# A change to a kernel

A Trainium2 kernel in raw Bass. Each change is traced through the code before it is run; then its result is given, and at the end why.

## The inputs

From the reference program:

~~~python
D_MODEL = 1024
BATCH = 1
SEQ = 512
DEPTH = 1
CHUNK = 64
Q_BLOCK = 128
ROPE_THETA = 500000.0
NORM_EPS = 1e-6
A_HEADS = 8
A_HEAD_DIM = 64
IDX_HEADS = 8
IDX_DIM = 64
TOPK_KEYS = 256
B_HEADS = 4
B_QK_DIM = 64
B_V_DIM = 2 * B_QK_DIM
ROT_DIM = A_HEAD_DIM // 4
N_EXPERTS = 32
TOP_EXPERTS = 4
D_EXPERT = 1024
SWIGLU_LIMIT = 7.0
SWIGLU_ALPHA = 1.702
MOE_BLOCK = 128
SPLITS = (A_HEADS * A_HEAD_DIM,
          A_HEAD_DIM,
          A_HEAD_DIM,
          IDX_HEADS * IDX_DIM,
          IDX_DIM,
          IDX_HEADS,
          B_HEADS * 2 * B_QK_DIM,
          B_HEADS * 2 * B_QK_DIM,
          B_HEADS * B_V_DIM)
D_IN = sum(SPLITS)
SPLIT_OFFSETS = np.cumsum(SPLITS)[:-1].tolist()
D_MIX = A_HEADS * A_HEAD_DIM + B_HEADS * B_V_DIM
kernel_name = 'hybrid_dsa_diffattn_moe_block'
_drawn_inputs = setup_inputs
def setup_inputs(seed: int = 0) -> dict:
    key = jax.random.key(seed)
    ks = jax.random.split(key, 24)
    f32 = jnp.float32
    L = DEPTH
    nrm = lambda k, shape, scale: jax.random.normal(k, shape, f32) * scale
    gain = lambda k, shape: 1.0 + 0.02 * jax.random.normal(k, shape, f32)
    x = jax.random.normal(ks[0], (BATCH, SEQ, D_MODEL), f32)
    offsets = jax.random.randint(ks[1], (BATCH, 1), 0, 4096) * CHUNK
    positions = (offsets + jnp.arange(SEQ)[None, :]).astype(jnp.int32)
    return {
        'x': x,
        'positions': positions,
        'g_attn': gain(ks[2], (L, D_MODEL)),
        'w_in': nrm(ks[3], (L, D_MODEL, D_IN), D_MODEL ** -0.5),
        'g_qa': gain(ks[4], (L, A_HEAD_DIM)),
        'g_ka': gain(ks[5], (L, A_HEAD_DIM)),
        'g_idx_k': gain(ks[6], (L, IDX_DIM)),
        'lambda_q1': nrm(ks[7], (L, B_QK_DIM), 0.1),
        'lambda_k1': nrm(ks[8], (L, B_QK_DIM), 0.1),
        'lambda_q2': nrm(ks[9], (L, B_QK_DIM), 0.1),
        'lambda_k2': nrm(ks[10], (L, B_QK_DIM), 0.1),
        'g_qb': gain(ks[11], (L, B_QK_DIM)),
        'g_kb': gain(ks[12], (L, B_QK_DIM)),
        'g_subln': gain(ks[13], (L, B_V_DIM)),
        'w_o': nrm(ks[14], (L, D_MIX, D_MODEL), D_MIX ** -0.5),
        'g_ffn': gain(ks[15], (L, D_MODEL)),
        'w_router': nrm(ks[16], (L, D_MODEL, N_EXPERTS), D_MODEL ** -0.5),
        'b_router': nrm(ks[17], (L, N_EXPERTS), 0.01),
        'w_gu': nrm(ks[18], (L, N_EXPERTS, D_MODEL, 2 * D_EXPERT), D_MODEL ** -0.5),
        'b_gu': nrm(ks[19], (L, N_EXPERTS, 2 * D_EXPERT), 0.02),
        'w_down': nrm(ks[20], (L, N_EXPERTS, D_EXPERT, D_MODEL), D_EXPERT ** -0.5),
        'b_down': nrm(ks[21], (L, N_EXPERTS, D_MODEL), 0.02),
    }
def setup_inputs(seed=0):
    import zlib
    import numpy as np
    out = dict(_drawn_inputs(seed))
    spreads = {}
    factors = {'g_qa': 4.275,
     'g_ka': 6.712,
     'lambda_k2': 12.84,
     'b_gu': 5.723,
     'b_down': 6.583,
     'b_router': 3.193,
     'g_kb': 2.79}
    for name, (base, spread) in spreads.items():
        noise = np.random.default_rng([zlib.crc32(name.encode()), seed]).standard_normal(out[name].shape)
        drawn = base * np.exp(spread * noise) if base else spread * noise
        out[name] = __import__('jax').numpy.asarray(drawn.astype(out[name].dtype))
    for name, factor in factors.items():
        out[name] = (out[name] * factor).astype(out[name].dtype)
    return out
~~~

## The kernel

This version passes the check below. Parts that the changes do not touch are left out, as marked.

~~~python
import math
from contextlib import ExitStack
import numpy as np
import concourse.bass as bass
from concourse import mybir
ALU = mybir.AluOpType
ACT = mybir.ActivationFunctionType
AX = mybir.AxisListType
F32 = mybir.dt.float32
F32R = mybir.dt.float32r
BF16 = mybir.dt.bfloat16
I32 = mybir.dt.int32
U32 = mybir.dt.uint32
P = 128
SEQ, D = 512, 1024
T = SEQ // P
KD = D // P
# ... lines 18 to 20 left out
HA, HI, HB, HD = 8, 8, 4, 64
# ... lines 22 to 24 left out
E, TOPE, DE = 32, 4, 1024
LIMIT, ALPHA = 7.0, 1.702
LAM_INIT = 0.8 - 0.6 * math.exp(0.0)
FAR = 2 ** 14
# ... lines 29 to 40 left out
WIDTH = [sum(n for _, n in c[1]) for c in CHUNKS] + [512, 512]
ITEMS = [(c, t) for c in range(len(CHUNKS)) for t in range(T) if not (CHUNKS[c][0] == "iq" and t == 0)]
# ... lines 43 to 131 left out
def number(kinds, count=lambda st: 1):
    at, out = 0, {}
    for st in PLAN:
        if st[0] in kinds:
# ... lines 136 to 146 left out
SCORE = number(("iscore", "score"))
PROD = number(("turn_p",))
HEADED = [u for u in range(len(ITEMS)) if has_heads(u)]
NORMED = [u for u in HEADED if CHUNKS[ITEMS[u][0]][0] != "iq"]
N_TOPK_SCORES = HI * (T - 1)
NG, ND = KD, KD // 2
NCH = NG + ND
# ... lines 154 to 159 stand in the diff
          w_gu, b_gu, w_down, b_down, out):
    with ExitStack() as ctx:
        at = {"free": 16512}
        def place(name, shape, dt, offset=None):
            size = int(np.prod(shape[1:])) * mybir.dt.size(dt)
            size = -(-size // 32) * 32
            if offset is None:
                offset = at["free"]
                at["free"] += size
            return nc.alloc_sbuf_tensor_at(name, shape, dt, offset=offset).ap()
        def sem(name):
            return ctx.enter_context(nc.semaphore(name))
        base = at["free"]
        W0 = place("W0", [P, 2, KD, 512], F32R)
        QA = place("QA", [P, HA, SEQ], F32R)
        W1 = place("W1", [P, 2, KD, 512], F32R)
        HT = place("HT", [P, 2, KD, SEQ], F32R)
        QB = place("QB", [P, 2 * HB, SEQ], F32R)
# ... lines 178 to 180 left out
        VB = place("VB", [P, T, 512], F32)
# ... lines 182 to 187 stand in the diff
        kept = at["free"]
        xs = place("xs", [P, T, D], F32, offset=base + 32768)
        squares = place("squares", [P, T, D], F32, offset=base + 49152)
        KB = W0
        IQ = QB
# ... lines 193 to 202 left out
        whl = place("whl", [P, HL, 2, 2048], F32R, offset=base + 49152)
# ... lines 204 to 211 stand in the diff
        xg1 = place("xg1", [P, D], F32, offset=o_qb + 45056)
        ysb = place("ysb", [P, D], F32, offset=o_qb + 50176)
        xg0 = place("xg0", [P, D], F32, offset=o_qb + 54272)
        xg = [xg0, xg1]
        oh = place("oh", [P, 2, T, P], BF16, offset=o_qb + 82944)
# ... lines 217 to 224 stand in the diff
        gden = place("gden", [P, T, E], F32, offset=o_qb + 62464)
        kef = place("kef", [P, T, E], F32, offset=o_qb + 62976)
        ident = place("ident", [P, P], F32)
# ... lines 228 to 260 left out
        iota = place("iota", [P, P], F32)
# ... lines 262 to 270 stand in the diff
        passed = place("passed", [P, 2 * E], U32)
# ... lines 272 to 278 stand in the diff
        GU, DN, TP = 0, 4, 6
# ... lines 280 to 288 left out
        dve_step = sem("dve_step")
# ... lines 290 to 311 left out
        score_ps = sem("score_ps")
# ... lines 313 to 328 left out
        x1_root = sem("x1_root")
# ... lines 330 to 335 left out
        picked = sem("picked")
# ... lines 337 to 342 stand in the diff
        chunk_hi = sem("chunk_hi")
        chunk_lo = sem("chunk_lo")
        chunk_used = sem("chunk_used")
        slots_ok = sem("slots_ok")
        pick_ok = sem("pick_ok")
        idx_ps = sem("idx_ps")
        idx_ok = sem("idx_ok")
        gates_ok = sem("gates_ok")
        gate_ps = sem("gate_ps")
# ... lines 352 to 359 stand in the diff
        xT_hi = sem("xT_hi")
# ... lines 361 to 369 left out
        yrow_ok = sem("yrow_ok")
        scattered = sem("scattered")
        round_step = sem("round_step")
        def rows_of(t):
            return slice(t * P, (t + 1) * P)
# ... lines 375 to 390 left out
        def split_w_lo(eng, m):
# ... lines 392 to 394 left out
            eng.tensor_tensor(b[:, 1], piece(m), b[:, 0].bitcast(F32), ALU.subtract).then_inc(w_lo, 1)
# ... lines 396 to 418 left out
        def wait_raw(eng, u):
            v = u - 4
            if v >= 0 and has_heads(v):
                eng.wait_ge(heads_lo, HEADED.index(v) + 1)
        def wait_stack(eng, u):
            k = HEADED.index(u)
            last = k - 1 if is_key(u) or (k and is_key(HEADED[k - 1])) else k - 2
# ... lines 426 to 428 left out
        def turned_heads(u, j):
            t = ITEMS[u][1]
            cols = rows_of(t)
# ... lines 432 to 438 left out
            dst = {"iq": IQ, "aq": QA, "bq": QB}[name]
# ... lines 440 to 465 left out
        def is0(r):
            return isinstance(r, int) and r == 0
        def after(eng, s, value):
            if not (isinstance(value, int) and value <= 0):
                eng.wait_ge(s, value)
# ... lines 471 to 474 left out
        def chunks():
            for i in range(E + 1):
                for c in range(NG if i < E else 0):
                    yield i, c
                for c in range(NG, NCH if i else NG):
# ... lines 480 to 482 left out
        def chunk_src(e, c):
            if c < NG:
                return w_gu[0, e, c * P:(c + 1) * P, :]
            return w_down[0, e].rearrange("(q j p) n -> q p j n", q=ND, j=2)[c - NG]
        def slot_ps(j):
# ... lines 488 to 493 stand in the diff
            after(eng, chunk_lo, PER_ROUND * r + n - RAW + 1)
            eng.dma_start(w if c < NG else w.rearrange("p (j n) -> p j n", j=2), chunk_src(e, c)) \
               .then_inc(landed[n % RAW], 16)
        def split_hi(act, r, e, c):
            n = chunk_no(e, c)
            act.wait_ge(landed[n % RAW], 16 * (PER_ROUND // RAW * r + n // RAW + 1))
            after(act, chunk_used, PER_ROUND * r + n - HL + 1)
            act.activation(whl[:, n % HL, 0, :], wraw[n % RAW], ACT.Copy).then_inc(chunk_hi, 1)
        def split_lo(eng, r, e, c):
            n = chunk_no(e, c)
            eng.wait_ge(chunk_hi, done(r, e, c))
            eng.tensor_tensor(whl[:, n % HL, 1, :], wraw[n % RAW], whl[:, n % HL, 0, :].bitcast(F32),
                              ALU.subtract).then_inc(chunk_lo, 1)
# ... lines 507 to 514 left out
        def _(sp):
            for t in range(T):
                sp.dma_start(xs[:, t, :], x[0, rows_of(t), :]).then_inc(x_in[t], 16)
            for m in range(4 * (WO + 2)):
# ... lines 519 to 528 left out
                if m == 3:
                    for dst, row in small:
                        sp.dma_start(dst, row, allow_slow_non_contiguous=True).then_inc(small_in, 16)
# ... lines 532 to 534 left out
            for t in range(T):
                if t >= 1:
                    sp.wait_ge(logit_ps, t)
                if t == T - 1:
                    sp.wait_ge(score_ps, SCORE["all"])
                    for h in range(2):
                        sp.dma_start(bg_raw[E * h:E * h + E, 0:2 * DE], b_gu[0]).then_inc(bg_in, 16)
                        sp.dma_start(bg_raw[E * h:E * h + E, 2 * DE:3 * DE], b_down[0]).then_inc(bg_in, 16)
                sp.dma_start(xres, x[0, rows_of(t), :]).then_inc(xres_in, 16)
# ... lines 544 to 547 left out
                sp.dma_start(out[0, rows_of(t), :], x1).then_inc(rows_out, 16)
                sp.wait_ge(h2_ok, t + 1)
                sp.dma_start(hd[rows_of(t), :], h2).then_inc(rows_out, 16)
# ... lines 551 to 559 left out
        def _(pool):
            steps = [0]
            def link(ins):
                steps[0] += 1
                ins.then_inc(pool_step, 1)
                pool.wait_ge(pool_step, steps[0])
            link(pool.memset(ident, 0.0))
            link(pool.affine_select(out=ident, in_=ident, compare_op=ALU.not_equal, fill=1.0, base=0,
                                    pattern=[[-1, P]], channel_multiplier=1))
            link(pool.tensor_copy(identb, ident))
# ... lines 570 to 575 left out
            link(pool.affine_select(out=tri, in_=ones, compare_op=ALU.is_gt, fill=0.0, base=0,
                                    pattern=[[1, P]], channel_multiplier=-1))
# ... lines 578 to 586 stand in the diff
            link(pool.affine_select(out=pick, in_=pick, compare_op=ALU.not_equal, fill=1.0, base=-E,
                                    pattern=[[-1, E + 1]], channel_multiplier=1))
# ... lines 589 to 591 left out
            for st in PLAN:
# ... lines 593 to 596 left out
                elif st[0] == "norm" and st[1] in NORMED:
                    u = st[1]
                    _, view = heads_of(u)
                    pool.wait_ge(scaled, NORMED.index(u) + 1)
                    pool.tensor_tensor(view, view, gain_of(u), ALU.mult).then_inc(gained, 1)
                elif st[0] == "sums" and st[1] in NORMED:
                    u = st[1]
                    n, _ = heads_of(u)
                    k = NORMED.index(u)
# ... lines 606 to 612 left out
                elif st[0] == "mix_norm":
                    pool.wait_ge(yroot, st[1] + 1)
                    link(pool.tensor_tensor(yB, yB, rstd[:, 4, 0:HB].unsqueeze(2)
# ... lines 616 to 621 stand in the diff
            pool.wait_ge(logit_ok, T)
            pool.memset(xg[0], 0.0).then_inc(xg_clear, 1)
# ... lines 624 to 628 left out
            def gather(r, j):
                pool.wait_ge(idx_ok, E * r + j + 1)
                after(pool, xT_ps, 2 * E * r + 2 * max(j - 1, 0))
                if not is0(r):
                    pool.tensor_tensor(passed[:, j:j + 1], zero, zero, ALU.add).then_inc(passed_ok, 1)
# ... lines 634 to 656 stand in the diff
        def _(act):
            act.dma_start(gcol, g_attn[0].rearrange("(k p) -> p k", p=P), allow_slow_non_contiguous=True) \
# ... lines 659 to 663 left out
            for st in PLAN:
# ... lines 665 to 687 left out
                elif kind == "proj":
# ... lines 689 to 692 left out
                    dst = raw[:, u % 4, 0:n] if has_heads(u) else VB[:, ITEMS[u][1], :]
# ... lines 694 to 697 left out
                elif kind == "split_heads":
# ... lines 699 to 707 left out
                    else:
                        act.activation(stk[:, k % 2, 0:n, 0:HD], view, ACT.Copy).then_inc(heads_hi, 1)
                elif kind == "turn_heads":
                    u = st[1]
                    if name_of(u) == "bq":
                        act.wait_ge(score_ps, N_TOPK_SCORES)
                    if name_of(u) == "bk":
                        act.wait_ge(projected, ITEM_NO[(WO - 2, T - 1)] + 1)
                    for j in range(turns_in(st)):
                        g = TURN[st] + j
                        act.wait_ge(turned, g + 1)
                        dst = turned_heads(u, j)[1]
# ... lines 720 to 722 left out
                        act.activation(dst, src, ACT.Copy).then_inc(turn_read[g % 2], 1)
                elif kind == "iscore":
                    v, w = SCORE[st], keys_of(st[1])
                    act.wait_ge(score_ps, v + 1)
# ... lines 727 to 774 left out
                elif kind == "turn_y":
                    t = st[1]
                    for j in range(2):
# ... lines 778 to 781 left out
                        act.activation(yT[:, 0, 4 * j:4 * j + 4, :],
                                       tbank(g).rearrange("p (k n) -> p k n", k=4), ACT.Copy) \
                           .then_inc(hi_ok, 1)
                elif kind == "setup":
                    act.wait_ge(angles, 1)
                    act.activation(sinr[:, :, HALF:ROT], ang, ACT.Sin).then_inc(sines, 1)
                    act.activation(cosr[:, :, 0:HALF], cyc, ACT.Sin).then_inc(sines, 1)
# ... lines 789 to 794 stand in the diff
                    act.wait_ge(acc_ps, T)
# ... lines 796 to 800 left out
                elif kind == "turn_h2":
# ... lines 802 to 807 left out
                    act.activation(h2T[:, 4 * j:4 * j + 4, :], tbank(g + j)
                                   .rearrange("p (k n) -> p k n", k=4), ACT.Copy).then_inc(turn_read[0], 1)
# ... lines 810 to 812 left out
            def slots(r, j):
                if is0(r) and j == 0:
# ... lines 815 to 817 left out
                after(act, gate_ps, E * r + j - 1 if j or not is0(r) else 0)
                after(act, slots_ok, E * r + j)
# ... lines 820 to 822 left out
                act.wait_ge(ohd_ok, E * r + j + 1)
# ... lines 824 to 833 stand in the diff
                    act.wait_ge(xT_ps, 2 * E * r + 2 * j + b + 1)
                    act.activation(xT[:, 0, 4 * b:4 * b + 4, :],
                                   ps[:, TP + b, :].rearrange("p (k n) -> p k n", k=4), ACT.Copy) \
                       .then_inc(xT_hi, 1)
            def turn_a_hi(r, e):
                after(act, chunk_used, PER_ROUND * r if e == 0 else done(r, e - 1, NCH - 1))
                for b in range(2):
                    act.wait_ge(aT_ps, 2 * E * r + 2 * e + b + 1)
                    act.activation(aT[:, 0, 4 * b:4 * b + 4, :],
                                   ps[:, TP + b, :].rearrange("p (k n) -> p k n", k=4), ACT.Copy) \
                       .then_inc(aT_hi, 1)
            def sigmoid(r, e):
                act.wait_ge(chunk_used, done(r, e, NG - 1))
                after(act, act_ok, E * r + e)
                act.activation(acts[:, 0, :].rearrange("p (a n) -> p a n", a=2), ps[:, GU:GU + 2, :], ACT.Sigmoid,
                               scale=ALPHA).then_inc(sig_ok, 1)
# ... lines 850 to 869 stand in the diff
                        pick_gu(r, 1)
                sigmoid(r, 0)
                turn_x_hi(r, 1)
                for i in range(1, E):
                    for c in range(NG):
# ... lines 875 to 880 left out
                            slots(r, i + 2)
# ... lines 882 to 889 stand in the diff
                    if i + 1 < E:
                        turn_x_hi(r, i + 1)
                    split_hi(act, r, i - 1, NCH - 1)
# ... lines 893 to 899 stand in the diff
            more_rounds(act, act_round)
        @block.vector
        def _(dve):
            steps = [0]
            def link(ins):
                steps[0] += 1
                ins.then_inc(dve_step, 1)
                dve.wait_ge(dve_step, steps[0])
            dve.wait_ge(x_sum, T)
            dve.tensor_scalar(ss[:, 4, 0:T], ss[:, 3, 0:T], 1.0 / D, EPS, ALU.mult, ALU.add).then_inc(x_mean, 1)
            for st in PLAN:
                kind = st[0]
                if kind == "turn_h":
                    k, g = st[1], TURN[st]
                    dve.wait_ge(hi_ok, SPLIT[st] + 1)
                    dve.scalar_tensor_tensor(out=HT[:, 1, k, :], in0=tbank(g), scalar=gcol[:, k:k + 1],
                                             in1=HT[:, 0, k, :].bitcast(F32), op0=ALU.mult,
                                             op1=ALU.subtract).then_inc(turn_read[g % 2], 1)
# ... lines 918 to 921 left out
                elif kind == "sums":
# ... lines 923 to 929 left out
                    if u in NORMED:
# ... lines 931 to 938 left out
                        dve.tensor_scalar(ss[:, k % 4, 0:n], ss[:, k % 4, 0:n], 1.0 / HD, EPS, ALU.mult,
                                          ALU.add).then_inc(summed, 1)
# ... lines 941 to 947 left out
                elif kind == "rope":
# ... lines 949 to 951 left out
                    if u in NORMED:
                        dve.wait_ge(gained, NORMED.index(u) + 1)
# ... lines 954 to 964 left out
                elif kind == "split_heads":
# ... lines 966 to 969 left out
                    if is_key(u):
                        for half_ in range(2):
                            cols = slice(half_ * HD, (half_ + 1) * HD)
# ... lines 973 to 979 left out
                elif kind == "iscore":
                    _, t, h = st
                    v, w = SCORE[st], keys_of(t)
                    dst = work[:, t - 1, 0:w]
# ... lines 984 to 1004 left out
                elif kind == "score":
                    n, v = st[1], SCORE[st]
                    t, j = n // 16, n % 16
                    dve.wait_ge(score_ps, v + 1)
# ... lines 1009 to 1024 left out
                elif kind == "mix_b":
# ... lines 1026 to 1028 left out
                    dve.tensor_scalar(ss[:, 4, 0:HB], ss[:, 4, 0:HB], 1.0 / (2 * HD), EPS, ALU.mult,
                                      ALU.add).then_inc(yss, 1)
# ... lines 1031 to 1046 left out
                elif kind == "setup":
# ... lines 1048 to 1052 left out
                    for scale in (2.0 ** 15, 1.0):
                        link(dve.tensor_scalar(cyc, ang, 1.0 / (2 * math.pi * scale), ROUND_BY, ALU.mult, ALU.add))
                        link(dve.tensor_scalar(cyc, cyc, ROUND_BY, None, ALU.subtract))
                        for part in TWO_PI:
                            link(dve.scalar_tensor_tensor(out=ang, in0=cyc, scalar=-part * scale, in1=ang,
                                                          op0=ALU.mult, op1=ALU.add))
                    link(dve.tensor_scalar(ang, ang, PI_BELOW, -PI_BELOW, ALU.min, ALU.max))
                    link(dve.scalar_tensor_tensor(out=cyc, in0=ang, scalar=-1.0, in1=ang, op0=ALU.mult, op1=ALU.max))
                    dve.tensor_scalar(cyc, cyc, -1.0, math.pi / 2, ALU.mult, ALU.add).then_inc(angles, 1)
                    link(dve.tensor_tensor(lamv[:, 0:2, :], lamv[:, 0:2, :], lamv[:, 2:4, :], ALU.mult))
                    dve.tensor_reduce(lams[:, 2:4], lamv[:, 0:2, :], AX.X, ALU.add).then_inc(lam_in, 1)
# ... lines 1064 to 1066 left out
                    link(dve.tensor_tensor(lams[:, 4:5], lams[:, 1:2], lams[:, 0:1], ALU.subtract))
                    link(dve.tensor_scalar(lams[:, 4:5], lams[:, 4:5], -LAM_INIT, None, ALU.add))
                    dve.wait_ge(sines, 2)
                    dve.tensor_scalar(sinr[:, :, 0:HALF], sinr[:, :, HALF:ROT], -1.0, None, ALU.mult)
# ... lines 1071 to 1077 stand in the diff
                                      ALU.subtract).then_inc(bg_ok, 1)
                elif kind == "post":
# ... lines 1080 to 1084 left out
                    dve.tensor_tensor(x1.rearrange("p (a n) -> p a n", a=2), ps[:, ACC:ACC + 2, :],
                                      xres.rearrange("p (a n) -> p a n", a=2), ALU.add).then_inc(x1_ok, 1)
# ... lines 1087 to 1091 left out
                elif kind == "post_norm":
                    t = st[1]
                    dve.wait_ge(x1_root, t + 1)
# ... lines 1095 to 1104 left out
                elif kind == "route":
# ... lines 1106 to 1109 left out
                    dve.tensor_tensor(lg[:, t, :], ps[:, ACC, 0:E], brt, ALU.add).then_inc(logit_ok, 1)
# ... lines 1111 to 1113 left out
            dve.tensor_tensor(gate, top8[:, :, 0:TOPE], top8[:, :, 0:1].to_broadcast([P, T, TOPE]),
                              ALU.subtract).then_inc(gates_in, 1)
# ... lines 1116 to 1124 left out
            link(dve.scalar_tensor_tensor(out=kef, in0=ps[:, TP + 1, 0:T * E].rearrange("p (t e) -> p t e", t=T),
                                          scalar=1.0, in1=selm, op0=ALU.add, op1=ALU.mult))
            link(dve.tensor_scalar(rank[:, :, 0:E], kef, -1.0, None, ALU.add))
            link(dve.tensor_reduce(cmax, ps[:, TP + 1, T * E:(T + 1) * E], AX.X, ALU.max))
            dve.tensor_copy(cnt, cmax).then_inc(routed, 1)
            def spread_gates():
                dve.wait_ge(gates_exp, 1)
                link(dve.tensor_reduce(gsum, gate, AX.X, ALU.add))
                link(dve.reciprocal(gsum, gsum))
                link(dve.tensor_tensor(gate, gate, gsum.unsqueeze(2).to_broadcast([P, T, TOPE]), ALU.mult))
                link(dve.tensor_tensor(onek.rearrange("p t k e -> p (t k) e"),
                                       one.rearrange("p t k e -> p (t k) e"),
# ... lines 1137 to 1142 stand in the diff
                        ins.then_inc(gates_ok, 1)
                    else:
# ... lines 1145 to 1156 stand in the diff
                    dve.wait_ge(xT_hi, 2 * E * r + 2 * j + b + 1)
                    dve.tensor_tensor(xT[:, 1, 4 * b:4 * b + 4, :],
# ... lines 1159 to 1164 stand in the diff
                    dve.tensor_tensor(aT[:, 1, 4 * b:4 * b + 4, :],
                                      ps[:, TP + b, :].rearrange("p (k n) -> p k n", k=4),
                                      aT[:, 0, 4 * b:4 * b + 4, :].bitcast(F32), ALU.subtract) \
                       .then_inc(aT_lo, 1)
            def lin(r, e):
                dve.wait_ge(chunk_used, done(r, e, NG - 1))
                dve.tensor_scalar(acts[:, 1, :].rearrange("p (a n) -> p a n", a=2), ps[:, GU + 2:GU + 4, :],
                                  LIMIT + 1.0, 1.0 - LIMIT, ALU.min, ALU.max).then_inc(lin_ok, 1)
            def activate(r, e):
# ... lines 1174 to 1178 left out
                after(dve, aT_ps, 2 * E * r + 2 * e)
                dve.scalar_tensor_tensor(out=acts[:, 2, :].rearrange("p (a n) -> p a n", a=2),
                                         in0=ps[:, GU:GU + 2, :], scalar=LIMIT,
                                         in1=acts[:, 1, :].rearrange("p (a n) -> p a n", a=2),
                                         op0=ALU.min, op1=ALU.mult).then_inc(act_ok, 1)
# ... lines 1184 to 1190 stand in the diff
                if is0(r):
# ... lines 1192 to 1194 left out
                if is0(r):
                    dve.wait_ge(chunk_lo, 2)
                    split_lo(dve, 0, 0, 2)
# ... lines 1198 to 1203 stand in the diff
                turn_x_lo(r, 1)
                activate(r, 0)
                for i in range(1, E):
                    for c in range(NG):
# ... lines 1208 to 1210 left out
                    for c in range(NG, NCH - 1):
                        split_lo(dve, r, i - 1, c)
                        if c == NG + 1 and i + 2 < E:
# ... lines 1214 to 1226 left out
        def _(pe):
# ... lines 1228 to 1239 left out
            for st in PLAN:
# ... lines 1241 to 1243 left out
                elif kind == "proj":
# ... lines 1245 to 1250 left out
                    dst = ps[:, ACC + u % 2, 0:WIDTH[c]]
# ... lines 1252 to 1257 left out
                elif kind == "turn_heads":
                    u = st[1]
                    pe.wait_ge(heads_lo, HEADED.index(u) + 1)
                    for j in range(turns_in(st)):
                        turn(TURN[st] + j, [s_.bitcast(F32) for s_ in turned_heads(u, j)[0]])
                elif kind == "iscore":
# ... lines 1264 to 1269 left out
                    dst = ps[:, S_BANK + v % 2, 0:w]
                    pe.matmul(dst, IQ[:, h, rows_of(t)], KAI[:, 0, 0, 0:w], start=True, stop=False)
                    pe.matmul(dst, IQ[:, h, rows_of(t)], KAI[:, 0, 1, 0:w], start=False, stop=True) \
                      .then_inc(score_ps, 1)
                elif kind == "score":
# ... lines 1275 to 1280 left out
                    dst = ps[:, S_BANK + v % 2, 0:w]
# ... lines 1282 to 1292 left out
                    pe.matmul(dst, q, keys[1], start=False, stop=True).then_inc(score_ps, 1)
# ... lines 1294 to 1300 left out
                elif kind == "values":
# ... lines 1302 to 1309 left out
                    for b in range(t + 1):
                        if which == "B":
                            dst, val = ps[:, OB, h * P:(h + 1) * P], VB[:, b, h * P:(h + 1) * P]
                        else:
                            dst, val = ps[:, OA, h * HD:(h + 1) * HD], VA[:, b, :]
# ... lines 1315 to 1347 left out
            for t in range(T):
                dst = ps[:, TP + 1, t * E:(t + 1) * E]
                for b in range(t):
                    pe.matmul(dst, ones, selb[:, b, :], start=(b == 0), stop=False)
                pe.matmul(dst, tri, selb[:, t, :], start=(t == 0), stop=True)
            for b in range(T):
                ins = pe.matmul(ps[:, TP + 1, T * E:(T + 1) * E], ones, selb[:, b, :], start=(b == 0),
                                stop=(b == T - 1))
            ins.then_inc(rank_ps, 1)
            def find(r, j):
# ... lines 1358 to 1372 stand in the diff
                pe.wait_ge(gslot_ok, E * r + min(j + 2, E))
                after(pe, aT_lo, 2 * E * r + 2 * max(j - 1, 0))
                pe.wait_ge(gathered[j % 2], 16 * (E // 2 * r + j // 2 + 1))
                for b in range(2):
                    for k in range(4):
                        ins = pe.transpose(ps[:, TP + b, k * P:(k + 1) * P],
                                           xg[j % 2][:, (4 * b + k) * P:(4 * b + k + 1) * P], ident)
                    ins.then_inc(xT_ps, 1)
            def turn_a(r, e):
                pe.wait_ge(act_ok, E * r + e + 1)
                for b in range(2):
                    for k in range(4):
# ... lines 1385 to 1390 stand in the diff
                w = whl[:, chunk_no(e, c) % HL].rearrange("p s (j n) -> p s j n", j=nj)
                last = c in (NG - 1, NCH - 1)
                for j in range(nj):
# ... lines 1394 to 1400 stand in the diff
                pe.wait_ge(pick_ok, E * r + i + 1)
                after(pe, act_ok, E * r + i)
                for q, bank in enumerate(banks):
                    ins = pe.matmul(bank, sel_gu, bgs[:, 512 * q:512 * q + 512], start=True, stop=False)
                ins.then_inc(bias_mm, 1)
                pe.wait_ge(xT_lo, 2 * E * r + 2 * i + 2)
                for c in range(NG):
# ... lines 1408 to 1425 stand in the diff
                    chunk_products(r, e, c, [[aT[:, a, k + j, :] for j in range(2)] for a in range(2)], banks)
            def pe_round(r):
                if is0(r):
# ... lines 1429 to 1432 left out
                find(r, 0)
                find(r, 1)
                find_gates(r, 0)
                find_gates(r, 1)
                if is0(r):
# ... lines 1438 to 1469 left out
~~~

## The check

Each version is built for the chip and then run in the instruction-level simulator with its race detector on. The run must end, and the outputs must be finite and agree with the reference within bounds. A version can fail by a data race, a semaphore race, a deadlock, NaN or inf, wrong values, a read of memory that it has not written, or a refusal by the build. The simulator fills memory that was never written with NaN and refuses most reads of bytes that still belong to an earlier tile.

## Change 1, to the kernel above

~~~diff
--- before.py
+++ after.py
@@ -154,6 +154,7 @@
 PER_ROUND = NCH * E
 RAW, HL = 8, 4
 SIG_TOP = 1.0 / (1.0 + math.exp(-ALPHA * LIMIT))
+DENSE_AT = [(0, 3), (0, 5), (0, 7), (1, 1)]
 ROUNDS = SEQ // P
 def build(nc, x, positions, g_attn, w_in, g_qa, g_ka, g_idx_k, lambda_q1, lambda_k1,
           lambda_q2, lambda_k2, g_qb, g_kb, g_subln, w_o, g_ffn, w_router, b_router,
@@ -182,6 +183,7 @@
         VA = place("VA", [P, T, HD], F32)
         raw = place("raw", [P, 4, 512], F32)
         sq = place("sq", [P, 2, 512], F32)
+        o_work = at["free"]
         work = place("work", [P, T - 1, SEQ], F32)
         rel = place("rel", [P, 2, SEQ], F32)
         maskA = place("maskA", [P, T, SEQ], BF16)
@@ -204,8 +206,8 @@
         o_qb = base + 49152 + 65536
         wraw = [place(f"wraw{s}", [P, 2048], F32, offset=base + 8192 * s if s < 6 else o_qb + 66560 + 8192 * (s - 6))
                 for s in range(RAW)]
-        bgs = place("bgs", [2 * E, 3072], F32R, offset=o_qb)
-        bg_raw = place("bg_raw", [2 * E, 3072], F32, offset=o_qb + 12288)
+        bgs = place("bgs", [P, 3072], F32R, offset=o_qb)
+        bg_raw = place("bg_raw", [P, 3072], F32, offset=o_qb + 12288)
         aT = place("aT", [P, 2, KD, P], F32R, offset=o_qb + 16384)
         xT = place("xT", [P, 2, KD, P], F32R, offset=o_qb + 24576)
         acts = place("acts", [P, 3, 1024], F32, offset=o_qb + 32768)
@@ -217,8 +219,9 @@
         rank = place("rank", [P, T, E + 1], F32, offset=o_qb + 63488)
         selm = place("selm", [P, T, E], F32, offset=o_qb + 64032)
         selb = place("selb", [P, T, E], BF16, offset=o_qb + 64544)
-        sel_gu = place("sel_gu", [2 * E, P], F32R, offset=o_qb + 64800)
-        sel_dn = place("sel_dn", [2 * E, P], F32R, offset=o_qb + 65312)
+        sel_gu = place("sel_gu", [P, P], F32R, offset=o_qb + 64800)
+        gdup = place("gdup", [P, T, 2, E], F32, offset=o_work)
+        gT = place("gT", [2 * E, 2, T * P], F32R, offset=o_work + 1024)
         at["free"] = kept
         one = place("one", [P, T, TOPE, E], F32, offset=o_qb + 58368)
         onek = place("onek", [P, T, TOPE, E], F32, offset=o_qb + 60416)
@@ -262,9 +265,7 @@
         tri = place("tri", [P, P], BF16)
         ones = place("ones", [P, P], BF16)
         tokf = place("tokf", [P, 1], F32)
-        tok1 = place("tok1", [P, T], BF16)
-        tokg = place("tokg", [P, T, E + 1, 3], BF16)
-        tok128 = place("tok128", [P, T], BF16)
+        tokg = place("tokg", [P, T, E + 1, 5], BF16)
         idx = place("idx", [P, E], U32)
         gslot = place("gslot", [P, E + 1], F32)
         zero = place("zero", [P, 1], U32)
@@ -272,7 +273,7 @@
         ohd = place("ohd", [P, T, P], BF16)
         cmax = place("cmax", [P, 1], F32)
         cnt = place("cnt", [P, 1], I32)
-        pick = place("pick", [2 * E, E + 1], F32)
+        pick = place("pick", [P, E + 1], F32)
         assert at["free"] <= nc.sbuf_usable_end, at["free"]
         ps = ctx.enter_context(nc.psum_tensor("ps", [P, 8, 512], F32))
         S_BANK, TP_BANK, ACC, OB, OA = 0, 2, 4, 6, 7
@@ -337,6 +338,7 @@
         rank_ps = sem("rank_ps")
         routed = sem("routed")
         bg_in = sem("bg_in")
+        bg_zero = sem("bg_zero")
         bg_hi = sem("bg_hi")
         bg_ok = sem("bg_ok")
         landed = [sem(f"landed{s}") for s in range(RAW)]
@@ -352,8 +354,11 @@
         gslot_ok = sem("gslot_ok")
         ohd_ok = sem("ohd_ok")
         passed_ok = sem("passed_ok")
-        sel_ok = sem("sel_ok")
-        down_bias_mm = sem("down_bias_mm")
+        gdup_ok = sem("gdup_ok")
+        gT_ps = sem("gT_ps")
+        gT_hi = sem("gT_hi")
+        gT_lo = sem("gT_lo")
+        dense_ps = sem("dense_ps")
         xg_clear = sem("xg_clear")
         gathered = [sem("gathered0"), sem("gathered1")]
         xT_ps = sem("xT_ps")
@@ -488,6 +493,7 @@
             return ps[:, GU if j == 1 else TP + 1, 0:1]
         def gates_ps(j):
             return ps[:, GU + 1 if j == 1 else TP, 0:3]
+        found_ps = ps[:, TP, 0:5]
         def load_chunk(eng, r, e, c):
             n = chunk_no(e, c)
             w = wraw[n % RAW]
@@ -578,9 +584,9 @@
             link(pool.iota(tokf, pattern=[[0, 1]], base=0, channel_multiplier=1,
                            allow_small_or_imprecise_dtypes=True))
             link(pool.memset(tokg, 0.0))
-            link(pool.tensor_copy(tok1, tokf.to_broadcast([P, T])))
+            link(pool.tensor_copy(tokg[:, :, :, 3], tokf.unsqueeze(2).to_broadcast([P, T, E + 1])))
             for t in range(T):
-                link(pool.memset(tok128[:, t:t + 1], float(P * t - FAR)))
+                link(pool.memset(tokg[:, t, :, 4], float(P * t - FAR)))
             link(pool.memset(pick, 0.0))
             link(pool.affine_select(out=pick, in_=pick, compare_op=ALU.not_equal, fill=1.0, base=0,
                                     pattern=[[-1, E + 1]], channel_multiplier=1))
@@ -616,6 +622,11 @@
                                             .to_broadcast([P, HB, 2 * HD]), ALU.mult))
                     pool.tensor_tensor(yB, yB, gsub.unsqueeze(1).to_broadcast([P, HB, 2 * HD]), ALU.mult) \
                         .then_inc(yb_ok, 1)
+                elif st[0] == "biases":
+                    pool.wait_ge(score_ps, SCORE["all"])
+                    pool.wait_ge(x1_root, T - 1)
+                    pool.memset(bg_raw[2 * E:P, :], 0.0).then_inc(bg_zero, 1)
+                    pool.wait_ge(bg_zero, 1)
                 elif st[0] == "post_mean":
                     pool.wait_ge(x1_mean, st[1] + 1)
                     pool.tensor_tensor(tss[:, 2:3], tss[:, 1:2], half[:, 0:1], ALU.pow).then_inc(x1_root, 1)
@@ -634,23 +645,32 @@
                 pool.indirect_dma_start(xg[j % 2], None, hd, bass.IndirectOffsetOnAxis(ap=idx[:, j:j + 1], axis=0),
                                         bounds_check=SEQ - 1, oob_is_err=False).then_inc(gathered[j % 2], 16)
             def scatter(r, e):
-                pool.wait_ge(yrow_ok, E * r + e + 1)
-                after(pool, scattered, 16 * (E * r + e))
+                pool.wait_ge(yrow_ok, T + E * r + e + 1)
+                pool.wait_ge(scattered, 16 * (T + E * r + e))
                 if not is0(r):
                     pool.tensor_tensor(passed[:, E + e:E + e + 1], zero, zero, ALU.add).then_inc(passed_ok, 1)
                 pool.indirect_dma_start(out[0], bass.IndirectOffsetOnAxis(ap=idx[:, e:e + 1], axis=0),
                                         ysb, None, bounds_check=SEQ - 1, oob_is_err=False,
                                         compute_op=ALU.add).then_inc(scattered, 16)
+            def add_dense(t):
+                pool.wait_ge(yrow_ok, t + 1)
+                after(pool, scattered, 16 * t)
+                pool.dma_start(out[0, rows_of(t), :], ysb, accum_op=ALU.add).then_inc(scattered, 16)
             def pool_round(r):
                 gather(r, 0)
                 gather(r, 1)
                 for i in range(E + 2):
+                    if is0(r) and i == 0:
+                        add_dense(0)
+                    if is0(r) and i == 1:
+                        for t in range(1, T):
+                            add_dense(t)
                     if i >= 2:
                         scatter(r, i - 2)
                     if i + 2 < E:
                         gather(r, i + 2)
                 after(pool, passed_ok, 2 * E * r)
-                pool.wait_ge(scattered, 16 * (E * r + E))
+                pool.wait_ge(scattered, 16 * (T + E * r + E))
             pool_round(0)
             more_rounds(pool, pool_round)
         @block.scalar
@@ -789,6 +809,7 @@
                     act.wait_ge(lam_in, 1)
                     act.activation(lams[:, 0:2], lams[:, 2:4], ACT.Exp).then_inc(lam_exp, 1)
                 elif kind == "biases":
+                    act.wait_ge(bg_zero, 1)
                     act.wait_ge(bg_ok, 1)
                     act.activation(bgs, bg_raw, ACT.Copy).then_inc(bg_hi, 1)
                 elif kind == "post_norm" and st[1] == T - 1:
@@ -824,10 +845,15 @@
                 act.activation(oh[:, j % 2], ohd, ACT.Relu, bias=1.0, scale=-1.0).then_inc(slots_ok, 1)
             def pick_gu(r, e):
                 after(act, bias_mm, E * r + e)
-                act.activation(sel_gu, pick[:, e:e + 1].to_broadcast([2 * E, P]), ACT.Copy).then_inc(pick_ok, 1)
-            def pick_dn(r, e):
-                after(act, down_bias_mm, E * r + e)
-                act.activation(sel_dn, pick[:, e:e + 1].to_broadcast([2 * E, P]), ACT.Copy).then_inc(sel_ok, 1)
+                act.activation(sel_gu, pick[:, e:e + 1].to_broadcast([P, P]), ACT.Copy).then_inc(pick_ok, 1)
+            def turn_g_hi():
+                act.wait_ge(gT_ps, 1)
+                act.activation(gT[:, 0, :], ps[0:2 * E, TP, :], ACT.Copy).then_inc(gT_hi, 1)
+            def dense_rows(t):
+                act.wait_ge(dense_ps, t + 1)
+                after(act, scattered, 16 * t)
+                act.activation(ysb.rearrange("p (a n) -> p a n", a=2), ps[:, DN:DN + 2, :], ACT.Copy) \
+                   .then_inc(yrow_ok, 1)
             def turn_x_hi(r, j):
                 after(act, chunk_used, PER_ROUND * r if j == 0 else done(r, j - 1, NG - 1))
                 for b in range(2):
@@ -850,20 +876,23 @@
             def y_rows(r, e):
                 act.wait_ge(chunk_used, done(r, e, NCH - 1))
                 act.wait_ge(gslot_ok, E * r + e + 1)
-                after(act, scattered, 16 * (E * r + e))
+                act.wait_ge(scattered, 16 * (T + E * r + e))
                 act.activation(ysb.rearrange("p (a n) -> p a n", a=2), ps[:, DN:DN + 2, :], ACT.Copy,
                                scale=gslot[:, e:e + 1]).then_inc(yrow_ok, 1)
             def act_round(r):
                 slots(r, 0)
                 slots(r, 1)
                 pick_gu(r, 0)
-                pick_dn(r, 0)
                 if is0(r):
                     split_hi(act, 0, 0, 2)
                     split_hi(act, 0, 0, 3)
                 turn_x_hi(r, 0)
                 for c in range(HL if is0(r) else 0, NG):
                     split_hi(act, r, 0, c)
+                    if is0(r) and c == 4:
+                        turn_g_hi()
+                    if is0(r) and c == 7:
+                        dense_rows(0)
                     if c == 5:
                         slots(r, 2)
                     if c == 6:
@@ -882,8 +911,8 @@
                         if c == 6:
                             if i + 1 < E:
                                 pick_gu(r, i + 1)
-                            if i >= 2:
-                                pick_dn(r, i - 1)
+                        if is0(r) and i == 1 and c in (1, 3, 5):
+                            dense_rows((c + 1) // 2)
                     for c in range(NG, NCH - 1):
                         split_hi(act, r, i - 1, c)
                     sigmoid(r, i)
@@ -893,7 +922,6 @@
                 for c in range(NG, NCH):
                     split_hi(act, r, E - 1, c)
                 y_rows(r, E - 2)
-                pick_dn(r, E - 1)
                 turn_a_hi(r, E - 1)
                 y_rows(r, E - 1)
             act_round(0)
@@ -1071,7 +1099,7 @@
                     link(dve.tensor_copy(cosr[:, :, HALF:ROT], cosr[:, :, 0:HALF]))
                 elif kind == "biases":
                     dve.wait_ge(bg_in, 64)
-                    dve.tensor_scalar(bg_raw[:, DE:2 * DE], bg_raw[:, DE:2 * DE], 1.0, None, ALU.add) \
+                    dve.tensor_scalar(bg_raw[0:2 * E, DE:2 * DE], bg_raw[0:2 * E, DE:2 * DE], 1.0, None, ALU.add) \
                        .then_inc(bg_ok, 1)
                     dve.wait_ge(bg_hi, 1)
                     dve.tensor_tensor(bgs[E:2 * E, :], bg_raw[E:2 * E, :], bgs[E:2 * E, :].bitcast(F32),
@@ -1137,6 +1165,8 @@
                                        gate.rearrange("p t k -> p (t k)").unsqueeze(2)
                                        .to_broadcast([P, T * TOPE, E]), ALU.mult))
                 link(dve.tensor_reduce(gden, onek.rearrange("p t k e -> p t e k"), AX.X, ALU.add))
+                dve.tensor_copy(gdup, gden.unsqueeze(2).to_broadcast([P, T, 2, E])).then_inc(gdup_ok, 1)
+                dve.wait_ge(gdup_ok, 1)
                 for n in range(3):
                     ins = dve.tensor_copy(tokg[:, :, 0:E, n], gden)
                     if n == 2:
@@ -1145,12 +1175,17 @@
                         link(ins)
                         link(dve.tensor_tensor(gden, gden, tokg[:, :, 0:E, n], ALU.subtract))
             def slot_rows(r, j):
-                dve.wait_ge(idx_ps, E * r + j + 1)
-                dve.tensor_scalar(idx[:, j:j + 1], slot_ps(j), float(FAR), None, ALU.add) \
-                   .then_inc(idx_ok, 1)
+                if j < 2:
+                    dve.wait_ge(idx_ps, 2 * r + j + 1)
+                    dve.tensor_scalar(idx[:, j:j + 1], slot_ps(j), float(FAR), None, ALU.add) \
+                       .then_inc(idx_ok, 1)
+                else:
+                    dve.wait_ge(gate_ps, E * r + j + 1)
+                    dve.tensor_scalar(idx[:, j:j + 1], found_ps[:, 3:4], found_ps[:, 4:5], float(FAR), ALU.add, ALU.add) \
+                       .then_inc(idx_ok, 1)
             def slot_gates(r, j):
                 dve.wait_ge(gate_ps, E * r + j + 1)
-                dve.tensor_reduce(gslot[:, j:j + 1], gates_ps(j), AX.X, ALU.add) \
+                dve.tensor_reduce(gslot[:, j:j + 1], gates_ps(j) if j < 2 else found_ps[:, 0:3], AX.X, ALU.add) \
                    .then_inc(gslot_ok, 1)
             def turn_x_lo(r, j):
                 for b in range(2):
@@ -1159,6 +1194,10 @@
                                       ps[:, TP + b, :].rearrange("p (k n) -> p k n", k=4),
                                       xT[:, 0, 4 * b:4 * b + 4, :].bitcast(F32), ALU.subtract) \
                        .then_inc(xT_lo, 1)
+            def turn_g_lo():
+                dve.wait_ge(gT_hi, 1)
+                dve.tensor_tensor(gT[:, 1, :], ps[0:2 * E, TP, :], gT[:, 0, :].bitcast(F32),
+                                  ALU.subtract).then_inc(gT_lo, 1)
             def turn_a_lo(r, e):
                 for b in range(2):
                     dve.wait_ge(aT_hi, 2 * E * r + 2 * e + b + 1)
@@ -1184,7 +1223,7 @@
             def dve_round(r):
                 if not is0(r):
                     dve.wait_ge(gate_ps, E * r)
-                    dve.wait_ge(scattered, 16 * E * r)
+                    dve.wait_ge(scattered, 16 * (T + E * r))
                     dve.tensor_scalar(iota, iota, float(P), None, ALU.add).then_inc(round_step, 1)
                 slot_rows(r, 0)
                 slot_rows(r, 1)
@@ -1198,6 +1237,8 @@
                 turn_x_lo(r, 0)
                 for c in range(3 if is0(r) else 0, NG):
                     split_lo(dve, r, 0, c)
+                    if is0(r) and c == 4:
+                        turn_g_lo()
                 slot_rows(r, 2)
                 slot_gates(r, 2)
                 lin(r, 0)
@@ -1358,15 +1399,21 @@
                 pe.wait_ge(slots_ok, E * r + j + 1)
                 dst = slot_ps(j)
                 for t in range(T):
-                    pe.matmul(dst, oh[:, j % 2, t, :], tok1[:, t:t + 1], start=(t == 0), stop=False)
-                    ins = pe.matmul(dst, oh[:, j % 2, t, :], tok128[:, t:t + 1], start=False,
+                    pe.matmul(dst, oh[:, j % 2, t, :], tokg[:, t, j, 3:4], start=(t == 0), stop=False)
+                    ins = pe.matmul(dst, oh[:, j % 2, t, :], tokg[:, t, j, 4:5], start=False,
                                     stop=(t == T - 1))
                 ins.then_inc(idx_ps, 1)
             def find_gates(r, j):
                 if is0(r) and j == 0:
                     pe.wait_ge(gates_ok, 1)
                 for t in range(T):
-                    ins = pe.matmul(gates_ps(j), oh[:, j % 2, t, :], tokg[:, t, j, :],
+                    ins = pe.matmul(gates_ps(j), oh[:, j % 2, t, :], tokg[:, t, j, 0:3],
+                                    start=(t == 0), stop=(t == T - 1))
+                ins.then_inc(gate_ps, 1)
+            def find_both(r, j):
+                pe.wait_ge(slots_ok, E * r + j + 1)
+                for t in range(T):
+                    ins = pe.matmul(found_ps, oh[:, j % 2, t, :], tokg[:, t, j, :],
                                     start=(t == 0), stop=(t == T - 1))
                 ins.then_inc(gate_ps, 1)
             def turn_x(r, j):
@@ -1385,6 +1432,20 @@
                         ins = pe.transpose(ps[:, TP + b, k * P:(k + 1) * P],
                                            acts[:, 2, (4 * b + k) * P:(4 * b + k + 1) * P], ident)
                     ins.then_inc(aT_ps, 1)
+            def turn_g():
+                pe.wait_ge(gdup_ok, 1)
+                for t in range(T):
+                    ins = pe.transpose(ps[0:2 * E, TP, rows_of(t)], gdup[:, t].rearrange("p a e -> p (a e)"), ident)
+                ins.then_inc(gT_ps, 1)
+            def dense_bias(t):
+                pe.wait_ge(gT_lo, 1)
+                after(pe, yrow_ok, t)
+                for q in range(2):
+                    cols = slice(2 * DE + 512 * q, 2 * DE + 512 * q + 512)
+                    for a in range(2):
+                        ins = pe.matmul(ps[:, DN + q, :], gT[:, a, rows_of(t)], bgs[0:2 * E, cols],
+                                        start=(a == 0), stop=(a == 1))
+                ins.then_inc(dense_ps, 1)
             def chunk_products(r, e, c, a, banks):
                 pe.wait_ge(chunk_lo, done(r, e, c))
                 nj = len(a[0])
@@ -1394,7 +1455,8 @@
                     for n, (x_, b) in enumerate(((0, 0), (0, 1), (1, 0))):
                         for q, bank in enumerate(banks):
                             ins = pe.matmul(bank, a[x_][j], w[:, b, j, 512 * q:512 * q + 512],
-                                            start=False, stop=last and j == nj - 1 and n == 2)
+                                            start=c == NG and j == 0 and n == 0,
+                                            stop=last and j == nj - 1 and n == 2)
                 ins.then_inc(chunk_used, 1)
             def gate_up(r, i):
                 banks = [ps[:, GU + q, :] for q in range(4)]
@@ -1408,18 +1470,16 @@
                     chunk_products(r, i, c, [[xT[:, a, c, :]] for a in range(2)], banks)
                     if c == 0 and i:
                         turn_a(r, i - 1)
+                    if is0(r) and i == 0 and c == 0:
+                        turn_g()
+                    if is0(r) and (i, c) in DENSE_AT:
+                        dense_bias(DENSE_AT.index((i, c)))
                     if c == 5 and i + 2 < E:
                         after(pe, aT_lo, 2 * E * r + 2 * i)
-                        find(r, i + 2)
-                        find_gates(r, i + 2)
+                        find_both(r, i + 2)
             def down(r, e):
                 banks = [ps[:, DN + q, :] for q in range(2)]
-                pe.wait_ge(sel_ok, E * r + e + 1)
-                after(pe, yrow_ok, E * r + e)
-                for q, bank in enumerate(banks):
-                    ins = pe.matmul(bank, sel_dn, bgs[:, 2 * DE + 512 * q:2 * DE + 512 * q + 512],
-                                    start=True, stop=False)
-                ins.then_inc(down_bias_mm, 1)
+                pe.wait_ge(yrow_ok, T + E * r + e)
                 pe.wait_ge(aT_lo, 2 * E * r + 2 * e + 2)
                 for c in range(NG, NCH):
                     k = 2 * (c - NG)
~~~

### Trace

1. The diff in order.
 - `DENSE_AT` is new, and `o_work` records the offset of `work`.
 - `bgs`, `bg_raw`, `sel_gu` and `pick` grow to 128 partitions. `sel_dn` goes. `gdup` is placed at `o_work` and `gT` at `o_work + 1024`.
 - `tokg` takes 5 columns and replaces `tok1` and `tok128`.
 - New semaphores are `bg_zero`, `gdup_ok`, `gT_ps`, `gT_hi`, `gT_lo` and `dense_ps`. `found_ps` is bank TP, columns 0:5.
 - Pool zeroes `bg_raw[64:128]`, adds `add_dense`, and shifts the `scattered` and `yrow_ok` counts by T.
 - Scalar waits for `bg_zero`, drops `pick_dn`, and adds `turn_g_hi` and `dense_rows`.
 - Vector writes `gdup`, adds `turn_g_lo`, and changes `slot_rows` and `slot_gates`.
 - PE adds `find_both`, `turn_g` and `dense_bias`, moves the down group's start flag to its first product, and drops the per-expert down bias.

2. Bias rows. Does anything leave partitions 64:128 of `bgs` unwritten? `pool.memset(bg_raw[2 * E:P, :], 0.0).then_inc(bg_zero, 1)` writes them, and the full Scalar copy waits for both `bg_zero` and `bg_ok`. Rows 0:64 come from four DMAs, 64 increments in all. The memset starts at partition 64 and runs after `score_ps` reaches `SCORE["all"]`. The PLAN position of "biases" is left out. Vector's bias step needs `bg_in`, whose loads SP issues only after `logit_ps` 3, so row block 2 has been normalised by then and `x1_root` can reach 3. Nothing printed shows a cycle.

3. `pick`. Row p, column e is 1 where p = e or p = e + 32, and rows 64:128 are zero for columns 0:31. Only column 32 gains a 1 at row 64, and `pick_gu` never takes that column. The gate/up bias is unchanged in value.

4. Start flag. For down, c = NG, j = 0, n = 0 gives start=True once for each of the two banks, because q is the inner loop. Each bank is cleared once and then accumulated. Gate/up has c < 8 and never starts there, and its bias matmul still starts it. The flags are sound.

5. Counts. `dense_rows` t = 0..3 raises `yrow_ok` to 4, and expert 0's `y_rows` makes it 5. `scatter(0,0)` waits for yrow 5 and `scattered` 64. `down(0,0)` waits for yrow 4. `dense_rows(3)` comes after Scalar's (1,5) split, and PE's last dense product comes at (1,1). These agree with no circular wait. `add_dense` accumulates during a DMA issued from the GpSimd queue, which the Trainium skill (DMA: Bandwidth & Descriptors) requires for accumulation. Each one waits for the previous one.

6. Where are `gdup` and `gT`? Offsets start from `base`. W0 is 32768, QA 16384, W1 32768 and HT 32768, so QB starts at base + 114688, which equals `o_qb`. QB takes 16384. Three placements (178 to 180) are hidden; call their total X. Then come VB 8192, VA 1024, raw 8192 and sq 4096, so `o_work` = o_qb + 37888 + X. After it come work 6144, rel 4096 and maskA 4096, giving `kept` = o_qb + 52224 + X.

7. What bounds X? The persistent `ident` starts at `kept`. The running kernel has wraw[6] at o_qb + 66560..74752, wraw[7] at 74752..82944 and `oh` at 82944..84992. `ident` feeds transposes throughout the expert loop, so `kept` must be at least o_qb + 84992, hence X ≥ 32768. With X = 32768 raw begins at 58368, exactly the offset of `one`, sq begins at 66560, exactly that of wraw[6], and maskA ends at 84992, exactly the end of `oh`. So `o_work` = o_qb + 70656.

8. Could a larger X clear the overlap? The new tiles take 1024 + 4096 = 5120 bytes. Moving them past `oh` needs X ≥ 47104. Then `kept` = 16512 + 114688 + 52224 + 47104 = 230528, above the 224 KiB (229376) that the Trainium skill (SBUF — State Buffer) gives per partition. Hence some part of wraw or `oh` is always hit. At the derived X, `gdup` is 70656..71680 inside wraw[6], and `gT` is 71680..75776, over wraw[6] and the first 1024 bytes of wraw[7].

9. Are the uses disjoint in time? In round 0 gate chunk c has n = c, since it lands first in the stream. Chunk 6 goes to wraw[6] and chunk 7 to wraw[7]. For n = 6, `after(eng, chunk_lo, PER_ROUND * r + n - RAW + 1)` gives 6 - 8 + 1 = -1, so no wait; n = 7 gives 0, also none. The hidden SP lines may delay the loads, but they cannot remove the rest of the conflict. Vector's `dve.tensor_copy(gdup, ...)` follows `gates_exp` and has no wait for `landed[6]`. Scalar's `turn_g_hi` writes `gT` right after split 4 and before its waits for `landed[6]` and `landed[7]`.

10. Middle trip. PE reads `gT` at (0,3), (0,5), (0,7) and (1,1). The products of chunk 6 precede (0,7), so chunk 6 must have landed in wraw[6] and been split by then. Yet `dense_bias(2)` still reads `gT[:, 0, 256:384]` at 72704..73216, inside that slot. If the load comes early, the tile writes destroy chunk 6; if late, the DMA overwrites live `gT`. No wait joins the load to `gdup_ok`, `gT_lo` or `dense_ps`. For the last reader at (1,1), the load of n = 14 waits only for `chunk_lo` 7, which says nothing about `dense_ps` either. Partitions 0:63 are shared on every schedule. The suspicion stands.

11. Remaining place. `found_ps` sits in TP bank 0. `find_both` waits for `aT_lo`, and the next transpose into TP waits for `gslot_ok`. Vector makes gslot after idx in order, so that reuse is guarded.

12. Forecast: the biases, flags and counts hold. The weight-chunk DMA into wraw[6]/wraw[7] and the `gdup`/`gT` accesses meet on the same bytes with no ordering. The detector should report that before the damaged values can be compared.

Verdict before the run: it fails with a data race (chance of passing: 5 in 100).

### Result

The version failed with a data race.

~~~text
RaceCondition: Single-core race (core 0)
WRITE(gdup_88) without proper synchronization with prior op WRITE(wraw6_73) that updates landed6 to 16, but this WRITE only waited on landed6 >= 0. The prior op is SDMA packets on HWDGE queue of SP (qSPDynamicHW) engines 0,1,2,3,4,5,6,7,8,9,10,11,12,13,14,15 (#76 on engine 0).
Prior Instruction I-262 :  SP DMACopy out=[dt.float32@wraw6_73_set:[[2048, 128], [1, 2048]]] in=[dt.float32@in_w_gu_dram_set+1572864:[[2048, 128], [1, 2048]]] queue=qSPDynamicHW mode=Copy oob_is_err=True cce_op=AluOpType.bypass single_packet=False ant_dge_precooked=True  update:S[landed6]+=16
Current Instruction I-10912 : DVE TensorCopy wait:S[dve_step]>=210 out=[dt.float32@gdup_88_set:[[256, 128], [1, 256]]] in=[dt.float32@gden_92_set:[[128, 128], [32, 4], [0, 2], [1, 32]]]  update:S[gdup_ok]++1
~~~

## Trying a fix

Steps 8 to 10 found it: `gdup_88`'s write waits on `dve_step` 210, never on the `landed6` 16 of `wraw6_73`. A repair needs bytes dead meanwhile, as in spent `bg_raw`. Separately, `dense_bias(2)` at (0, 7) awaits `dense_rows(1)`, queued behind `turn_x_hi(0, 1)`, which needs PE's later `turn_x(0, 1)`: deadlock.

~~~diff
--- before.py
+++ after.py
@@ -155,5 +155,5 @@
 RAW, HL = 8, 4
 SIG_TOP = 1.0 / (1.0 + math.exp(-ALPHA * LIMIT))
-DENSE_AT = [(0, 3), (0, 5), (0, 7), (1, 1)]
+DENSE_AT = [(0, 3), (0, 5), (1, 0), (1, 1)]
 ROUNDS = SEQ // P
 def build(nc, x, positions, g_attn, w_in, g_qa, g_ka, g_idx_k, lambda_q1, lambda_k1,
@@ -184,5 +184,4 @@
         raw = place("raw", [P, 4, 512], F32)
         sq = place("sq", [P, 2, 512], F32)
-        o_work = at["free"]
         work = place("work", [P, T - 1, SEQ], F32)
         rel = place("rel", [P, 2, SEQ], F32)
@@ -221,6 +220,6 @@
         selb = place("selb", [P, T, E], BF16, offset=o_qb + 64544)
         sel_gu = place("sel_gu", [P, P], F32R, offset=o_qb + 64800)
-        gdup = place("gdup", [P, T, 2, E], F32, offset=o_work)
-        gT = place("gT", [2 * E, 2, T * P], F32R, offset=o_work + 1024)
+        gdup = place("gdup", [P, T, 2, E], F32, offset=o_qb + 16384)
+        gT = place("gT", [2 * E, 2, T * P], F32R, offset=o_qb + 12288)
         at["free"] = kept
         one = place("one", [P, T, TOPE, E], F32, offset=o_qb + 58368)
~~~

`gT` fills 12288..16384 after `o_qb`, spent `bg_raw` bytes below `aT`. `gdup` borrows `aT`'s first 1024 bytes; `turn_g` reads them before `turn_a`, whose `aT_ps` gates the first `aT` write. `dense_bias(2)` at (1, 0) waits for `yrow_ok` 2, which Scalar reaches at (1, 1) with `chunk_used` 6. No space total grows. The risks are a left-out tile on those bytes and left-out queue order, so passing is likely but not sure. Chance of passing: 72 in 100.

The patched version passed the check.

The run confirms that both edits together give a version that passes, which was not run on a chip. It tested neither edit alone, so the circular wait rests on the code. The patch cures the race by giving `gdup` and `gT` bytes that no weight slot uses, and adds no wait. It gives up only the early place of `dense_bias(2)`, now after gate/up product (1, 0). The printed code shows no other place to mend.

## Why change 1 failed

The deciding rule, from the message, is that a compute engine's write over bytes that an earlier DMA writes must be ordered after that DMA's completion. The DMA page of the Trainium skill agrees that landing is known only from the full semaphore count. Before the change, `landed` and `chunk_lo` guarded the slots between the loads and the splits of the expert rounds, and no printed gate tile lay on them. A chip would be harmed (not run): either chunk 6 or the gate tiles lose bytes.

The trace in hindsight. The forecast of a data race was right. Steps 6 to 10 decided it. Step 7 inferred the total size of the three left-out placements, and the message confirms that `gdup` meets `wraw6`.

Step 5, "no circular wait", is false, and step 12's "counts hold" repeats it. The link that closes the circle is `xT_ps` 3: `turn_x_hi(0, 1)` waits for it, only PE's `turn_x(0, 1)` raises it that far, and no `turn_x` call stands in the loop before (0,7).

Step 11, "waits for `aT_lo`", is false in round 0, i = 0: the value is 0 and `after` issues nothing. The `gT_lo` wait at (0,3) guards that bank.

To carry over. When a change places a new tile at the offset of an old one, list every tile already laid over those bytes and check which are live or loading during the new tile's life. When it adds a producer and consumer pair inside a pipelined loop, follow what the consuming engine must pass before it reaches its step.
